# A change to a kernel

A Trainium2 kernel in raw Bass. Each change is traced through the code before it is run; then its result is given, and at the end why.

## The inputs

From the reference program:

~~~python
D_MODEL = 1024
BATCH = 1
SEQ = 4096
DEPTH = 1
DEC_BATCH = 1
DEC_SEQ = 64
PAST_LEN = 4096
CHUNK = 64
RET_HEADS = 4
RET_DK = D_MODEL // 8
RET_DV = D_MODEL // 8
RET_WIDTH = RET_HEADS * RET_DV
ATT_HEAD_DIM = 64
ATT_Q_HEADS = (D_MODEL // 2) // ATT_HEAD_DIM
ATT_KV_HEADS = 2
ATT_GROUP = ATT_Q_HEADS // ATT_KV_HEADS
ATT_WIDTH = ATT_Q_HEADS * ATT_HEAD_DIM
WINDOW = 128
MIX_WIDTH = RET_WIDTH + ATT_WIDTH
IN_WIDTH = (2 * RET_HEADS * RET_DK + RET_HEADS * RET_DV + RET_WIDTH
            + ATT_WIDTH + 2 * ATT_KV_HEADS * ATT_HEAD_DIM + ATT_WIDTH)
ROPE_BASE = 10000.0
NORM_EPS = 1e-6
GN_EPS = 1e-5
kernel_name = "hymba_retention_swa_sink_stream_step"
_drawn_inputs = setup_inputs
def setup_inputs(seed: int = 0) -> dict:
    key = jax.random.key(seed)
    ks = jax.random.split(key, 16)
    f = jnp.float32
    D = D_MODEL
    x_prompt = jax.random.normal(ks[0], (BATCH, SEQ, D), f)
    x_sample = jax.random.normal(ks[1], (DEC_BATCH, DEC_SEQ, D), f)
    c_prompt = jax.random.normal(ks[2], (BATCH, D), f)
    c_sample = jax.random.normal(ks[3], (DEC_BATCH, D), f)
    state_ret = 0.5 * jax.random.normal(ks[4], (DEPTH, DEC_BATCH, RET_HEADS, RET_DK, RET_DV), f)
    cache_k = jax.random.normal(ks[5], (DEPTH, DEC_BATCH, WINDOW, ATT_KV_HEADS, ATT_HEAD_DIM), f)
    cache_v = jax.random.normal(ks[6], (DEPTH, DEC_BATCH, WINDOW, ATT_KV_HEADS, ATT_HEAD_DIM), f)
    norm_g = 1.0 + 0.02 * jax.random.normal(ks[7], (DEPTH, D), f)
    w_ada = 0.5 * jax.random.normal(ks[8], (DEPTH, D, 3 * D), f) * D ** -0.5
    b_ada = 0.01 * jax.random.normal(ks[9], (DEPTH, 3 * D), f)
    w_in = jax.random.normal(ks[10], (DEPTH, D, IN_WIDTH), f) * D ** -0.5
    sink = 0.5 * jax.random.normal(ks[11], (DEPTH, ATT_Q_HEADS), f)
    w_out = jax.random.normal(ks[12], (DEPTH, MIX_WIDTH, D), f) * MIX_WIDTH ** -0.5
    final_g = 1.0 + 0.02 * jax.random.normal(ks[13], (D,), f)
    return {"x_prompt": x_prompt, "x_sample": x_sample, "c_prompt": c_prompt, "c_sample": c_sample,
            "state_ret": state_ret, "cache_k": cache_k, "cache_v": cache_v,
            "norm_g": norm_g, "w_ada": w_ada, "b_ada": b_ada, "w_in": w_in, "sink": sink,
            "w_out": w_out, "final_g": final_g}
def setup_inputs(seed=0):
    import zlib
    import numpy as np
    out = dict(_drawn_inputs(seed))
    spreads = {}
    factors = {'sink': 38.765, 'final_g': 7.524}
    for name, (base, spread) in spreads.items():
        noise = np.random.default_rng([zlib.crc32(name.encode()), seed]).standard_normal(out[name].shape)
        drawn = base * np.exp(spread * noise) if base else spread * noise
        out[name] = __import__('jax').numpy.asarray(drawn.astype(out[name].dtype))
    for name, factor in factors.items():
        out[name] = (out[name] * factor).astype(out[name].dtype)
    return out
~~~

## The kernel

This version passes the check below. Parts that the changes do not touch are left out, as marked.

~~~python
import itertools
from contextlib import ExitStack
import concourse.bass as bass
from concourse import mybir
F32 = mybir.dt.float32
F32R = mybir.dt.float32r
ALU = mybir.AluOpType
ACT = mybir.ActivationFunctionType
P = 128
D = 1024
KC = D // P
SEQ = 4096
NT = SEQ // P
SAMPLE = NT
# ... lines 15 to 28 left out
def build_program(nc, x_prompt, x_sample, c_prompt, c_sample, state_ret, cache_k, cache_v, norm_g, w_ada,
# ... lines 30 to 34 left out
    with ctx:
        def sb(name, shape, dt=F32, where=ctx):
            return where.enter_context(nc.sbuf_tensor(name, shape, dt))
        def sem(name):
            return ctx.enter_context(nc.semaphore(name))
        wh = sb("wh", [P, 4, KC, COLS], F32R)
        wl = sb("wl", [P, 4, KC, COLS], F32R)
        hf = sb("hf", [P, KC, P])
        hh0 = sb("hh0", [P, KC, P], F32R)
# ... lines 44 to 61 left out
        stage4 = sb("stage4", [P, 2048], F32, opening)
        opening.close()
        hh1 = sb("hh1", [P, KC, P], F32R, phase_a)
        hl1 = sb("hl1", [P, KC, P], F32R, phase_a)
# ... lines 66 to 93 left out
        c_wide = k_t[:, 0:KC * 32].rearrange("p (k c) -> p k c", k=KC)
        bias_rows = sb("bias_rows", [P, COLS], F32, phase_a)
        phase_a.close()
        wkvh = sb("wkvh", [P, KC, KV], F32R)
        wkvl = sb("wkvl", [P, KC, KV], F32R)
# ... lines 99 to 114 left out
        yh = sb("yh", [P, KC, P], F32R)
        yl = sb("yl", [P, KC, P], F32R)
# ... lines 117 to 132 left out
        hf_flat = hf[:, 0:4, :].rearrange("p k r -> p (k r)")
        hhs, hls = [hh0, hh1], [hl0, hl1]
        stages = [stage01[:, 0], stage01[:, 1], stage23[:, 0], stage23[:, 1], stage4[:, :]]
        bank = [ctx.enter_context(nc.psum_tensor(f"bank{i}", [P, COLS], F32)) for i in range(8)]
        za0, za1, xb0, xb1, qs_b, ky_b, out_b, upd_b = bank
        swap = xb1
        x_banks = (xb0, xb1), (out_b, upd_b)
        qv_b, kg_b, out0_b, out1_b = bank[0:4]
# ... lines 141 to 147 stand in the diff
        w_hi_done, w_lo_done, gate_rows, gate_stored, b_rows_loaded = (
            sem(n) for n in ("w_hi_done", "w_lo_done", "gate_rows", "gate_stored", "b_rows_loaded"))
        x_loaded, rope_loaded, h_stored, yr_stored = (sem(n) for n in ("x_loaded", "rope_loaded", "h_stored", "yr_stored"))
        ssq_done, rstd_mean, rstd_done, xn_done, x_transposed, h_done, hi_done, lo_done = (
            sem(n) for n in ("ssq_done", "rstd_mean", "rstd_done", "xn_done", "x_transposed", "h_done", "hi_done", "lo_done"))
        za_ready = sem("za_ready")
        zq_read, q_done, qt_done, zk_read, k_done, k_transposed, kt_done = (
            sem(n) for n in ("zq_read", "q_done", "qt_done", "zk_read", "k_done", "k_transposed", "kt_done"))
        q_mul, k_mul = sem("q_mul"), sem("k_mul")
        vdec_done, v_done, rg_tanh, rg_done, s_ready, st_done, out_ready, upd_ready, state_done = (
            sem(n) for n in ("vdec_done", "v_done", "rg_tanh", "rg_done", "s_ready", "st_done", "out_ready",
                             "upd_ready", "state_done"))
        gn_stat_done, gn_mv_done, gn_var_done, gn_rstd_done, gn_done, yr_done = (
            sem(n) for n in ("gn_stat_done", "gn_mv_done", "gn_var_done", "gn_rstd_done", "gn_done", "yr_done"))
        state_out, wide_set = sem("state_out"), sem("wide_set")
        rows_cleared, h_front, hi_front, lo_front = sem("rows_cleared"), sem("h_front"), sem("hi_front"), sem("lo_front")
        fixed_loaded, out_tab_loaded, last_yr_loaded, hb_loaded, yr_loaded, cache_loaded, newer_loaded, older_v_loaded, kv_out = (
            sem(n) for n in ("fixed_loaded", "out_tab_loaded", "last_yr_loaded", "hb_loaded", "yr_loaded", "cache_loaded", "newer_loaded",
                             "older_v_loaded", "kv_out"))
        xb_loaded = [sem(f"xb{u}_loaded") for u in range(2)]
        y_stored = [sem(f"y{u}_stored") for u in range(2)]
        b_set, b_split, bh_hi, zb_ready = (sem(n) for n in ("b_set", "b_split", "bh_hi", "zb_ready"))
        kv_done, aq_done, qk_turned, qk_hi, qk_lo, v_shifted, old_turned = (
            sem(n) for n in ("kv_done", "aq_done", "qk_turned", "qk_hi", "qk_lo", "v_shifted", "old_turned"))
        aqk_stored, aqk_loaded, g_stored, g_loaded = (
            sem(n) for n in ("aqk_stored", "aqk_loaded", "g_stored", "g_loaded"))
        p_stored = [sem(f"p{half}_stored") for half in range(2)]
        p_loaded = [sem(f"p{half}_loaded") for half in range(2)]
        sb_ready, max_done, bias_done, sarg_done, exp_done, pt_done, pv_ready = (
            sem(n) for n in ("sb_ready", "max_done", "bias_done", "sarg_done", "exp_done", "pt_done", "pv_ready"))
        ag_tanh, ag_done, den_done, rden_done, gate_scaled, gate_turned, ya_done, ya_hi, ya_lo = (
            sem(n) for n in ("ag_tanh", "ag_done", "den_done", "rden_done", "gate_scaled", "gate_turned", "ya_done",
                             "ya_hi", "ya_lo"))
        yr_turned, first_masked = sem("yr_turned"), sem("first_masked")
        q_stored, q_loaded, q_turned = sem("q_stored"), sem("q_loaded"), sem("q_turned")
        k_stored, k_loaded = sem("k_stored"), sem("k_loaded")
        xn_stored, xp_loaded, x_turned = sem("xn_stored"), sem("xp_loaded"), sem("x_turned")
        yr_hi, yr_split, o0_ready, o1_ready, o0_read, o1_read, x0_added, x1_added = (
            sem(n) for n in ("yr_hi", "yr_split", "o0_ready", "o1_ready", "o0_read", "o1_read", "x0_added", "x1_added"))
        fsq0_done, fsq_done, fsum_done, fmean_done, frstd_done, fin_done = (
            sem(n) for n in ("fsq0_done", "fsq_done", "fsum_done", "fmean_done", "frstd_done", "fin_done"))
        block = ctx.enter_context(nc.Block())
        def wait(eng, s, value):
            if not (isinstance(value, int) and value <= 0):
                eng.wait_ge(s, value)
        def phase_a_over(eng):
            eng.wait_ge(yr_done, SAMPLE + 1)
            eng.wait_ge(yr_stored, 16 * (SAMPLE + 1))
            eng.wait_ge(state_out, 32)
# ... lines 197 to 201 left out
        w_ada_k = w_ada.rearrange("(p k) n -> p k n", k=KC)
        pieces = [("ada", w_ada_k[:, k, 0:2 * D]) for k in range(KC)]
# ... lines 204 to 214 left out
        for n in range(len(pieces)):
            s = n % 4 if n < N_EARLY else n % 2
            if KC + 4 <= n < KC + 8:
                s = (4, 0, 1, 2)[n - KC - 4]
# ... lines 219 to 222 left out
        split_no = {n: i for i, n in enumerate(split_pieces)}
        ada_no = {n: i for i, n in enumerate(n for n, p in enumerate(pieces) if p[0] in ("ada", "gate"))}
        def stage_view(n):
            ap = stages[slot_of[n]]
            if pieces[n][0] == "ada":
                return ap
            width = {"w": COLS, "gate": D, "kv": KV}[pieces[n][0]]
            return ap.rearrange("p (k n) -> p k n", n=width)
# ... lines 231 to 237 stand in the diff
            before = [m for m in range(n) if slot_of[m] == slot_of[n]]
            if before:
                wait_piece_used(eng, before[-1])
            if isinstance(pieces[n][1], list):
                for g, src in enumerate(pieces[n][1]):
                    eng.dma_start(stage_view(n)[g * HD:(g + 1) * HD], src).then_inc(stage_loaded[slot_of[n]], 16)
            else:
                eng.dma_start(stage_view(n), pieces[n][1]).then_inc(stage_loaded[slot_of[n]], 16)
        def arrived(eng, n):
            eng.wait_ge(stage_loaded[slot_of[n]], 16 * turn_of[n])
        def part_of(n, low):
            if pieces[n][0] == "kv":
                return (wkvl if low else wkvh)[:, :, :]
            g, k = pieces[n][2:]
            return (wl if low else wh)[:, g, k:k + 4, :]
        def free_of_phase_a(eng, n):
            if n > N_EARLY:
                eng.wait_ge(za_ready, 4 * SAMPLE + pieces[n][2] + 1)
        def split_hi(act, n):
            arrived(act, n)
            free_of_phase_a(act, n)
# ... lines 259 to 271 stand in the diff
            for t in range(2 * lead):
                slot(t // 2, t % 2)
            with eng.Fori(lead, NT // 2 - 1) as i:
# ... lines 275 to 284 left out
        def h_of(i, t):
            return (yh, yl) if static(i) and t == 1 else (hh0, hl0)
        def y_of(i, t):
            return (hh0, hl0) if static(i) and t == SAMPLE else (yh, yl)
# ... lines 289 to 299 left out
        def weighed(i, t, c):
            second = kg_b if static(i) and (t == 0 or t >= NT - 1) else out0_b
# ... lines 302 to 304 left out
        def ag_bank(i, t):
            return (out0_b, out1_b)[t] if static(i) and t <= 1 else kg_b
        def static(i):
            return isinstance(i, int)
# ... lines 309 to 311 left out
        def _(sp):
            for c, src in enumerate((c_prompt, c_sample)):
                sp.dma_start(c_in[:, c, :], src.rearrange("b (p k) -> (b p) k", k=KC)).then_inc(c_loaded, 16)
# ... lines 315 to 325 left out
            for n in range(4, FIRST_W + 2):
# ... lines 327 to 329 left out
            for n in range(FIRST_W + 2, FIRST_W + 4):
                load_piece(sp, n)
            sp.wait_ge(h_done, 1)
            sp.wait_ge(h_front, 1)
            sp.dma_start(h_dram[0], hf[:, :, :].rearrange("p k r -> p (k r)")).then_inc(h_stored, 16)
# ... lines 335 to 337 left out
            for n in range(FIRST_W + 4, FIRST_GATE):
                load_piece(sp, n)
            sp.dma_start(decay[:, :], decay_tab).then_inc(decay_loaded, 16)
# ... lines 341 to 345 left out
            def slot(i, u):
                t = 2 * i + u
                if static(i) and t == SAMPLE:
# ... lines 349 to 352 left out
                    sp.dma_start(hf[:, :, :].rearrange("p k r -> p (k r)"), h_dram[0]).then_inc(hb_loaded, 16)
# ... lines 354 to 373 left out
                if not static(i) or t + 1 <= SAMPLE:
                    wait(sp, h_done, t + 2)
                    sp.dma_start(h_dram[t + 1], hf[:, :, :].rearrange("p k r -> p (k r)")).then_inc(h_stored, 16)
                    wait(sp, zk_read, t + 1)
                    sp.dma_start(rope[:, :], rope_tab[t + 1]).then_inc(rope_loaded, 16)
                if static(i) and t == SAMPLE + 1:
                    sp.wait_ge(b_split, 1)
                    sp.dma_start(hf[:, :, :].rearrange("p k r -> p (k r)"), h_dram[1]).then_inc(hb_loaded, 16)
# ... lines 382 to 390 left out
                if static(i) and t < 4:
                    load_piece(sp, FIRST_GATE + t)
# ... lines 393 to 419 left out
            def aqk_out(i, u):
                t = 2 * i + u
                wait(sp, kv_done, t + 1)
# ... lines 423 to 426 left out
                if static(i) and t in (NT - 1, SAMPLE):
                    k_new, v_new = (k_prompt, v_prompt) if t == NT - 1 else (k_sample, v_sample)
                    sp.dma_start(k_new.rearrange("p (b c) -> p b c", b=4), key_rows(slice(0, P))).then_inc(kv_out, 16)
                    sp.dma_start(v_new, v_rows[u][:, :]).then_inc(kv_out, 16)
            def aqk_in(i, u):
                t = 2 * i + u
                wait(sp, aqk_stored, 4 * 16 * (t + 1))
                if static(i) and t in (NT - 1, SAMPLE):
                    sp.wait_ge(kv_out, 32 * (t - NT + 2))
                sp.dma_start(aqk_row[:, :, :].rearrange("p b n -> p (b n)"), aqk_dram[t]).then_inc(aqk_loaded, 16)
# ... lines 437 to 445 left out
            aqk_in(0, 0)
# ... lines 447 to 450 left out
            def slot_b(i, u):
# ... lines 452 to 456 left out
                if not static(i) or 1 <= t < SAMPLE:
                    wait(sp, b_split, t + 1)
                    sp.dma_start(hf[:, :, :].rearrange("p k r -> p (k r)"), h_dram[t + 1]).then_inc(hb_loaded, 16)
                if static(i) and t == SAMPLE:
                    sp.wait_ge(qk_turned, t)
                    sp.dma_start(key_rows(slice(0, HALF)), cache_k[HALF:P, :].rearrange("p (b c) -> p b c", b=4)
# ... lines 463 to 465 left out
                if static(i) and t == SAMPLE + 1:
                    sp.wait_ge(pv_ready, t - 1)
                    for again in range(2):
# ... lines 469 to 479 stand in the diff
                if mid:
                    p_back(*prev, 1)
                    wait(sp, gate_scaled, t)
                    store_blocks(g_dram[t - 1], a_gates[1 - u][:, :].rearrange("p (b n) -> p b n", b=4), g_stored)
                if front and not starting:
                    aqk_in(i, u)
# ... lines 486 to 522 left out
        def _(pool):
# ... lines 524 to 530 left out
            def prep(i, u):
                t = 2 * i + u
                wait(pool, ssq_done, t + 1)
                nc.gpsimd.tensor_tensor(meansq, ssq[:, 0:1], norm_eps, ALU.add).then_inc(rstd_mean, 1)
                wait(pool, rstd_mean, t + 1)
                wait(pool, xn_done, t)
# ... lines 537 to 543 stand in the diff
                    wait(pool, gn_done, t - 1)
                    nc.gpsimd.tensor_tensor(gn_var, gn_mv[:, :, 1], gn_eps, ALU.add).then_inc(gn_var_done, 1)
                    wait(pool, gn_var_done, t)
                    nc.gpsimd.tensor_tensor(gn_rstd, gn_var, neg_half[:, 0:4], ALU.pow).then_inc(gn_rstd_done, 1)
                if static(i) and t == NT - 2:
                    pool.wait_ge(xn_done, NT)
# ... lines 550 to 560 stand in the diff
                nc.gpsimd.tensor_tensor(ak[:, 0, :], zero.to_broadcast([P, P]), zero.to_broadcast([P, P]), ALU.add)
            nc.gpsimd.memset(v_prev[:, :], 0.0).then_inc(b_set, 1)
            def slot_b(i, u):
# ... lines 564 to 581 left out
        def _(act):
# ... lines 583 to 591 left out
            def modulate(i, u, sample=False, chunks=range(KC)):
# ... lines 593 to 600 left out
                if sample:
                    nc.scalar.activation(hf[:, :, 0:HALF], heads(xn[:, :], KC)[:, :, 0:HALF], ACT.Copy)
                for k in chunks:
# ... lines 604 to 608 left out
                    last = nc.scalar.activation(hf[:, k, lo:P], src, ACT.Identity, bias=h_shift[:, k, c:c + 1],
                                                scale=h_scale[:, k, c:c + 1])
                last.then_inc(h_done, 1)
            def split_hb(i, u):
# ... lines 613 to 620 left out
                nc.scalar.activation(h_of(i, t)[0][:, :, :], hf[:, :, :], ACT.Copy).then_inc(bh_hi, 1)
            def slot(i, u):
                t = 2 * i + u
                front = not static(i) or t <= SAMPLE
                back = not static(i) or t >= 1
                nxt = (i + (u + 1) // 2, (u + 1) % 2)
                if not static(i) or t + 1 <= SAMPLE:
                    if not (static(i) and t == 0):
                        square(*nxt)
                    if static(i) and t == 0:
# ... lines 631 to 636 stand in the diff
                    for n in range(B_Q, B_OUT):
                        split_hi(act, n)
                if front:
                    wait(act, vdec_done, t + 1)
                    wait(act, out_ready, t)
                    nc.scalar.activation(v_row[:, :], za0[:, :], ACT.Copy).then_inc(v_done, 1)
# ... lines 643 to 646 left out
                if front:
                    if pe_turns(i, t):
                        wait(act, k_transposed, 2 if t else 1)
                        wait(act, s_ready, t)
                        nc.scalar.activation(k_t[:, :], ky_b[:, :], ACT.Copy).then_inc(kt_done, 1)
                    wait(act, za_ready, 4 * t + 4)
                    wait(act, yr_done, t)
                    nc.scalar.activation(r_gate[:, :], za1[:, :], ACT.Tanh, scale=0.5).then_inc(rg_tanh, 1)
            square(0, 0)
# ... lines 656 to 661 stand in the diff
                split_hi(act, n)
            phase_tiles(act, slot, SAMPLE + 1, lead=3)
# ... lines 664 to 685 left out
            def kv_rows_out(i, u):
# ... lines 687 to 691 left out
                rows = slice(HALF if static(i) and t == SAMPLE else 0, P)
                nc.scalar.activation(key_rows(rows), kg_b[rows, 0:P].rearrange("p (b c) -> p b c", b=4), ACT.Copy)
                nc.scalar.activation(v_of(i, u)[rows, :], kg_b[rows, P:2 * P], ACT.Copy).then_inc(kv_done, 1)
            def aq_rows_out(i, u):
                t = 2 * i + u
                wait(act, zb_ready, 3 * t + 2)
                for g in range(2):
                    last = nc.scalar.activation(aqk_row[:, 2 * g:2 * g + 2, 0:P].rearrange("p e (j c) -> p e j c", j=4),
                                                by_blocks(qv_b[:, g * KV:(g + 1) * KV]), ACT.Copy)
                last.then_inc(aq_done, 1)
            def gate_tanh(i, u):
# ... lines 703 to 705 left out
                for g in range(2):
                    cols = slice(g * KV, (g + 1) * KV)
                    last = nc.scalar.activation(blocked(a_gates[u][:, cols]), by_blocks(ag_bank(i, t)[:, cols]), ACT.Tanh, scale=0.5)
                last.then_inc(ag_tanh, 1)
            def gated_hi(i, t):
# ... lines 711 to 714 left out
                nc.scalar.activation(y_of(i, t - 2)[0][:, 4:8, :].rearrange("p j (i r) -> p j i r", i=4),
                                     g_t[:, :, :, :].rearrange("p i j r -> p j i r"), ACT.Copy).then_inc(ya_hi, 1)
            def queries_hi(i, u):
# ... lines 718 to 720 left out
                for half in range(2):
                    nc.scalar.activation(pair_of(aq_h, half), queries_f(half), ACT.Copy)
                if static(i) and t == SAMPLE:
                    act.wait_ge(old_turned, 1)
                    nc.scalar.activation(ak_h[:, 0, :], old_keys_t, ACT.Copy)
                nc.scalar.activation(key_slots(ak_h, u).rearrange("p s (i r) -> p s i r", i=4),
                                     aqk_f[:, :, 4, :].unsqueeze(1).to_broadcast([P, 1 + u, 4, 32]),
                                     ACT.Copy).then_inc(qk_hi, 1)
# ... lines 729 to 744 left out
            def slot_b(i, u):
# ... lines 746 to 748 left out
                back = not static(i) or 2 <= t <= SAMPLE + 2
# ... lines 750 to 766 left out
                elif not static(i) or t >= 3:
                    squares_of_row()
                if back:
# ... lines 770 to 772 left out
                elif mid:
# ... lines 774 to 792 left out
        def _(dve):
# ... lines 794 to 809 left out
                V.transpose(xn[:, :], xp[:, :]).then_inc(x_turned, 1)
            def split_h(i, u):
# ... lines 812 to 818 stand in the diff
                t = 2 * i + u
                wait(dve, bh_hi, t + 1)
                V.tensor_tensor(h_of(i, t)[1][:, :, :], hf[:, :, :], h_of(i, t)[0][:, :, :].bitcast(F32),
                                ALU.subtract).then_inc(b_split, 1)
# ... lines 823 to 836 left out
            def slot(i, u):
                t = 2 * i + u
                front = not static(i) or t <= SAMPLE
                back = not static(i) or t >= 1
                nxt = (i + (u + 1) // 2, (u + 1) % 2)
                more = not static(i) or t + 1 <= SAMPLE
# ... lines 843 to 846 left out
                if more and not (static(i) and t == 0):
                    normalise(*nxt)
                if back:
                    wait(dve, s_ready, t)
                    wait(dve, out_ready, t - 1)
                    if static(i) and t == 1:
                        dve.wait_ge(decay_loaded, 16)
# ... lines 854 to 865 left out
                if static(i) and t == 0:
                    for n in range(FIRST_W + 4, FIRST_W + 6):
                        split_lo(dve, n)
                if back:
# ... lines 870 to 878 left out
                    for h in range(RH):
                        cols = slice(h * DK, (h + 1) * DK)
# ... lines 881 to 885 left out
                if more and not (static(i) and t == 0):
                    turn_x(*nxt)
                if back:
                    wait(dve, gn_rstd_done, t)
                    wait(dve, yr_stored, 16 * (t - 1))
                    for h in range(RH):
                        cols = slice(h * DK, (h + 1) * DK)
                        last = V.tensor_scalar(r_out[:, cols], out_b[:, cols], gn_mv[:, h, 0:1], gn_rstd[:, h:h + 1],
                                               ALU.subtract, ALU.mult)
# ... lines 895 to 898 left out
                if front:
# ... lines 900 to 903 left out
                    if static(i) and t == 0:
                        split_lo(dve, FIRST_W + 6)
                        dve.wait_ge(tab_loaded, 32)
# ... lines 907 to 912 stand in the diff
                    else:
                        wait(dve, q_loaded, 4 * 16 * t)
                        V.transpose(q_t[:, :], q_row[:, :]).then_inc(q_turned, 1)
                        wait(dve, q_turned, t + 1)
# ... lines 917 to 923 stand in the diff
                    for h in range(RH):
                        V.tensor_scalar(state_s[:, h * DK:(h + 1) * DK], state_s[:, h * DK:(h + 1) * DK],
# ... lines 926 to 937 left out
                if static(i) and t == 4:
                    dve.wait_ge(ada_used, KC + 4)
                    dve.wait_ge(b_rows_loaded, 64)
                    for j in range(4):
                        rows = slice(32 * j, 32 * j + 2)
# ... lines 943 to 945 left out
            dve.wait_ge(ada_used, KC)
# ... lines 947 to 963 left out
            for k in range(KC // 2):
                last = V.tensor_scalar(hf[:, k, :], xb0[:, k * P:(k + 1) * P], h_scale[:, k, 0:1],
                                       h_shift[:, k, 0:1], ALU.mult, ALU.add)
            last.then_inc(h_front, 1)
            front = slice(0, KC // 2)
            dve.wait_ge(h_front, 1)
            V.tensor_copy(hh0[:, front, :], hf[:, front, :]).then_inc(hi_front, 1)
# ... lines 971 to 978 stand in the diff
                split_lo(dve, n)
            normalise(0, 1)
            for n in range(FIRST_W + 2, FIRST_W + 4):
# ... lines 982 to 984 left out
            def row_max(i, u, half):
                t = 2 * i + u
                n = 2 * t + half + 1
                wait(dve, sb_ready, n)
                wait(dve, sarg_done, n - 1)
                for g in range(2):
                    if static(i) and t == 0:
                        for outside in (slice(0, P), slice(3 * HALF, 4 * HALF)):
                            V.tensor_scalar(s_banks[2 * half + g][:, outside], s_banks[2 * half + g][:, outside], 0.0, MASKED,
                                            ALU.mult, ALU.add).then_inc(first_masked, 1)
                        dve.wait_ge(first_masked, 4 * half + 2 * g + 2)
                    m = 4 * half + 2 * g
                    last = V.tensor_reduce(s_max[:, m:m + 2], s_banks[2 * half + g][:, 0:6 * HALF].rearrange("p (c k) -> p c k", c=2),
                                           mybir.AxisListType.X, ALU.max)
                last.then_inc(max_done, 1)
                hs = slice(4 * half, 4 * half + 4)
                wait(dve, max_done, n)
                wait(dve, exp_done, n - 2)
                V.scalar_tensor_tensor(s_bias[:, hs], s_max[:, hs], -SCORE_SCALE, neg_sink[:, hs], ALU.mult,
                                       ALU.min).then_inc(bias_done, 1)
                wait(dve, bias_done, n)
                V.tensor_tensor(sink_arg[:, hs], s_bias[:, hs], neg_sink[:, hs], ALU.subtract).then_inc(sarg_done, 1)
# ... lines 1007 to 1012 left out
            def split_yr(i, u):
                t = 2 * i + u
                last_one = static(i) and t == SAMPLE
                if last_one:
                    dve.wait_ge(last_yr_loaded, 4 * 16)
                    dve.wait_ge(yr_split, t)
# ... lines 1019 to 1021 left out
                turned = hf[:, 4:8, :] if static(i) and t == NT - 1 else yr_f
                V.transpose(turned[:, :, :].rearrange("p k r -> p (k r)"),
                            hf_flat if last_one else yr_in[:, :]).then_inc(yr_turned, 1)
                if static(i) and t == NT - 1:
                    row_max(i + 1, 0, 0)
                    row_max(i + 1, 0, 1)
                wait(dve, yr_turned, t + 1)
                y_hi, y_lo = y_of(i, t)
# ... lines 1030 to 1035 left out
                V.tensor_tensor(y_lo[:, 0:4, :], turned[:, :, :], y_hi[:, 0:4, :].bitcast(F32), ALU.subtract).then_inc(yr_split, 1)
# ... lines 1037 to 1044 left out
            def gated_lo(i, t):
                wait(dve, ya_hi, t - 1)
                wait(dve, o1_ready, t - 2)
                y_hi, y_lo = y_of(i, t - 2)
                V.tensor_tensor(y_lo[:, 4:8, :].rearrange("p j (i r) -> p j i r", i=4), ya,
                                y_hi[:, 4:8, :].rearrange("p j (i r) -> p j i r", i=4).bitcast(F32),
                                ALU.subtract).then_inc(ya_lo, 1)
# ... lines 1052 to 1075 left out
            def turn_queries(t):
                wait(dve, aqk_loaded, 16 * (t + 1))
                wait(dve, qk_hi, t)
                wait(dve, qk_lo, t)
                V.transpose(aqk_f[:, :, :, :].rearrange("p i j r -> p (i j r)"),
                            aqk_row[:, :, :].rearrange("p b n -> p (b n)")).then_inc(qk_turned, 1)
            def queries_lo(i, u):
                t = 2 * i + u
                wait(dve, qk_hi, t + 1)
                for half in range(2):
                    V.tensor_tensor(pair_of(aq_l, half), queries_f(half), pair_of(aq_h, half).bitcast(F32), ALU.subtract)
                if static(i) and t == SAMPLE:
                    dve.wait_ge(old_turned, 1)
                    V.tensor_tensor(ak_l[:, 0, :], old_keys_t, ak_h[:, 0, :].bitcast(F32), ALU.subtract)
                V.tensor_tensor(key_slots(ak_l, u).rearrange("p s (i r) -> p s i r", i=4),
                                aqk_f[:, :, 4, :].unsqueeze(1).to_broadcast([P, 1 + u, 4, 32]),
                                key_slots(ak_h, u).rearrange("p s (i r) -> p s i r", i=4).bitcast(F32),
                                ALU.subtract).then_inc(qk_lo, 1)
# ... lines 1094 to 1098 left out
            def first_out(i, u):
# ... lines 1100 to 1103 left out
                wait(dve, yr_split, t - 1)
                V.tensor_tensor(o_part, out0_b[:, :], out_gate[:, 0:COLS], ALU.mult).then_inc(o0_read, 1)
                wait(dve, xb_loaded[u], 16 * i)
                wait(dve, o0_read, t - 1)
                V.tensor_tensor(xr[:, 0:COLS], xr[:, 0:COLS], o_part, ALU.add).then_inc(x0_added, 1)
            def second_out(i, u):
                t = 2 * i + u
                xr = xts[u]
                wait(dve, o1_ready, t - 1)
                wait(dve, x0_added, t - 1)
                V.tensor_tensor(o_part, out1_b[:, :], out_gate[:, COLS:D], ALU.mult).then_inc(o1_read, 1)
                wait(dve, o1_read, t - 1)
                V.tensor_tensor(xr[:, COLS:D], xr[:, COLS:D], o_part, ALU.add).then_inc(x1_added, 1)
            def first_tiles():
# ... lines 1118 to 1126 left out
                row_max(0, 0, 0)
                row_max(0, 0, 1)
                split_yr(0, 0)
                turn_queries(1)
                scale_gate(1, 1)
                queries_lo(0, 1)
# ... lines 1133 to 1152 stand in the diff
                front = not static(i) or t <= SAMPLE
                mid = not static(i) or 1 <= t <= SAMPLE + 1
                back = not static(i) or 2 <= t <= SAMPLE + 2
# ... lines 1156 to 1161 left out
                if back:
                    gated(i, t)
                if mid and not (static(i) and t == SAMPLE + 1):
                    row_max(*prev, 0)
                    row_max(*prev, 1)
                if back:
# ... lines 1168 to 1173 left out
                if back and not (static(i) and t - 2 >= NT - 1):
# ... lines 1175 to 1193 left out
                if front:
                    turn_queries(t)
                    queries_lo(i, u)
                if back:
# ... lines 1198 to 1204 left out
                    second_out(i, u)
# ... lines 1206 to 1209 left out
        def _(pe):
            mm = nc.tensor.matmul
            def dense(out, xh, xl, weights, part=(0, 1, 2), chunks=range(KC), first=True, last=True):
                w_hi, w_lo = weights
                passes = [(xh, w_hi), (xh, w_lo), (xl, w_hi)]
                for n in part:
                    a, b = passes[n]
                    for k in chunks:
                        ins = mm(out, a[:, k, :], b[:, k, :], start=first and n == part[0] and k == chunks[0],
                                 stop=last and n == part[-1] and k == chunks[-1])
                return ins
            def group(g):
                return wh[:, g], wl[:, g]
            def transpose_x(t):
                pe.wait_ge(xn_done, t + 1)
                for k in range(KC):
# ... lines 1226 to 1230 left out
            for k in range(KC):
# ... lines 1232 to 1234 left out
                for j in range(4):
                    last = mm(out_b[32 * j:32 * j + 32, :], c_wide[:, k, :], stages[slot_of[k]][:, j * COLS:(j + 1) * COLS],
                              start=k == 0, stop=k == KC - 1, tile_position=(0, 32 * j))
# ... lines 1238 to 1242 left out
            def dense_first(out, g):
                if g == 0:
                    pe.wait_ge(w_hi_done, 1)
                    pe.wait_ge(hi_front, 1)
                    dense(out, hh0, hl0, group(0), part=(0,), chunks=range(4), last=False)
                    pe.wait_ge(lo_front, 1)
                    dense(out, hh0, hl0, group(0), part=(2,), chunks=range(4), first=False, last=False)
                    pe.wait_ge(w_hi_done, 2)
                    pe.wait_ge(hi_done, 1)
                    dense(out, hh0, hl0, group(0), part=(0,), chunks=range(4, 8), first=False, last=False)
# ... lines 1253 to 1266 stand in the diff
                wait(pe, b_split, t + 1)
# ... lines 1268 to 1275 stand in the diff
            def slot(i, u):
                t = 2 * i + u
                front = not static(i) or t <= SAMPLE
                back = not static(i) or t >= 1
                first = static(i) and t == 0
                h_hi, h_lo = hhs[u], hls[u]
                if front:
                    if first:
                        dense_first(za0[:, :], 0).then_inc(za_ready, 1)
                    else:
                        wait(pe, lo_done, t + 1)
                        wait(pe, v_done, t)
                        dense(za0[:, :], h_hi, h_lo, group(0)).then_inc(za_ready, 1)
                if back:
# ... lines 1290 to 1292 left out
                    for h in range(RH):
                        c = slice(h * DK, (h + 1) * DK)
# ... lines 1295 to 1298 left out
                    for h in range(RH):
                        c = slice(h * DK, (h + 1) * DK)
# ... lines 1301 to 1304 left out
                    for h in range(RH):
                        c = slice(h * DK, (h + 1) * DK)
# ... lines 1307 to 1310 left out
                if static(i) and t == SAMPLE + 1:
                    dense_kv(0, 0)
                    pe.wait_ge(w_lo_done, split_no[B_GATE - 1] + 1)
                    pe.wait_ge(v_done, SAMPLE + 1)
                    dense(qv_b[:, :], hh0, hl0, group(0)).then_inc(zb_ready, 1)
                    pe.wait_ge(w_lo_done, split_no[B_OUT - 1] + 1)
                    dense(ag_bank(0, 0)[:, :], hh0, hl0, group(1)).then_inc(zb_ready, 1)
                if first:
                    transpose_x(1)
                if front:
# ... lines 1321 to 1323 left out
                    else:
                        dense(za1[:, :], h_hi, h_lo, group(1)).then_inc(za_ready, 1)
                    if pe_turns(i, t):
                        wait(pe, q_done, t + 1)
                        wait(pe, st_done, t)
                        for h in range(RH):
                            c = slice(h * DK, (h + 1) * DK)
# ... lines 1331 to 1335 left out
                    else:
                        dense(za0[:, :], h_hi, h_lo, group(2)).then_inc(za_ready, 1)
                if front:
                    wait(pe, zk_read, t + 1)
                    early, late = ((0, 2), (1,)) if first else ((0, 1), (2,))
                    if first:
                        pe.wait_ge(w_hi_done, 8)
                    dense(za1[:, :], h_hi, h_lo, group(3), part=early, last=False)
                    if pe_turns(i, t):
                        wait(pe, k_done, t + 1)
                        for h in range(RH):
                            c = slice(h * DK, (h + 1) * DK)
                            last = nc.tensor.transpose(ky_b[:, c], k_row[:, c], ident[:, :])
# ... lines 1349 to 1355 stand in the diff
                        n = FIRST_GATE + s
                        arrived(pe, n)
                        for kk in range(2):
                            for j in range(4):
                                last = mm(xb0[32 * j:32 * j + 2, 0:KV], c_silu[:, 2 * s + kk, :],
                                          stage_view(n)[:, kk, j * KV:(j + 1) * KV], start=s == 0 and kk == 0,
# ... lines 1362 to 1364 left out
            def scores(i, u):
                t = 2 * i + u
                if static(i) and t == 0:
                    pe.wait_ge(b_set, 2)
                wait(pe, qk_hi, t + 1)
                wait(pe, qk_lo, t + 1)
                for half in range(2):
                    wait(pe, exp_done, 2 * (t - 1) + half + 1)
                    for c in range(2):
                        for n, (q, k) in enumerate(((aq_h, ak_h), (aq_h, ak_l), (aq_l, ak_h))):
                            for g in range(2):
                                rows = slice(g * HD, (g + 1) * HD)
                                last = mm(s_banks[2 * half + g][:, c * 3 * HALF:(c + 1) * 3 * HALF],
                                          q[rows, 2 * half + c, :],
                                          window(k, rows, u, c), start=n == 0, stop=n == 2, tile_position=(g * HD, 0))
                    last.then_inc(sb_ready, 1)
            def weigh(i, u):
# ... lines 1382 to 1387 left out
                wait(pe, kv_done, t + 1)
                wait(pe, ag_done, SAMPLE + 1 if static(i) and t == NT - 1 else t + 1)
                wait(pe, o0_read, t)
# ... lines 1391 to 1393 left out
                for c in range(2):
                    v = newer if c else v_prev
                    for g in range(2):
                        cols = slice(g * HD, (g + 1) * HD)
                        mm(weighed(i, t, c)[cols, :], v[:, cols], p_t[:, :, g, 2 * c, :], start=True, stop=False,
                           tile_position=(0, g * HD))
                for g in range(2):
                    cols = slice(g * HD, (g + 1) * HD)
                    for c in range(2):
                        rows = slice(c * HALF, (c + 1) * HALF)
# ... lines 1404 to 1407 left out
            def first_tiles():
                dense_kv(0, 1)
                pe.wait_ge(aq_done, 1)
                dense(qv_b[:, :], *h_of(0, 1), group(0)).then_inc(zb_ready, 1)
                dense(ag_bank(0, 1)[:, :], *h_of(0, 1), group(1)).then_inc(zb_ready, 1)
                scores(0, 0)
# ... lines 1414 to 1425 stand in the diff
                weigh(0, 0)
                pe.wait_ge(ya_done, 1)
                dense(kg_b[:, :], *h_of(1, 2), group(1)).then_inc(zb_ready, 1)
                pe.wait_ge(ya_hi, 1)
                pe.wait_ge(ya_lo, 1)
                dense(out0_b[:, :], *y, group(2), chunks=range(4, 8), first=False).then_inc(o0_ready, 1)
                dense(out1_b[:, :], *y, group(3), chunks=range(4, 8), first=False).then_inc(o1_ready, 1)
                dense_kv(1, 1)
                weigh(0, 1)
            def slot_b(i, u):
# ... lines 1436 to 1438 left out
                back = not static(i) or 2 <= t <= SAMPLE + 2
# ... lines 1440 to 1444 left out
                if mid and not (static(i) and t == SAMPLE + 1):
                    scores(*prev)
                if front:
# ... lines 1448 to 1451 left out
                    dense(qv_b[:, :], *h_of(i, t), group(0)).then_inc(zb_ready, 1)
                    wait(pe, kv_done, t + 1)
                    dense(kg_b[:, :], *h_of(i, t), group(1)).then_inc(zb_ready, 1)
                if back:
                    y = y_of(i, t - 2)
                    wait(pe, yr_split, t - 1)
                    if not (static(i) and t > SAMPLE):
                        wait(pe, ya_hi, t - 1)
                        wait(pe, ya_lo, t - 1)
                        wait(pe, o0_read, t - 2)
                        dense(out0_b[:, :], *y, group(2)).then_inc(o0_ready, 1)
                        wait(pe, o1_read, t - 2)
                        if static(i) and t == SAMPLE:
                            dense(out1_b[:, :], *y, group(3), part=(0, 1), last=False)
                            scores(i, u)
                            dense(out1_b[:, :], *y, group(3), part=(2,), first=False).then_inc(o1_ready, 1)
# ... lines 1468 to 1475 stand in the diff
                        wait(pe, ya_lo, t - 1)
                        dense(out0_b[:, :], *y, group(2), chunks=range(4, 8), first=False).then_inc(o0_ready, 1)
                        dense(out1_b[:, :], *y, group(3), chunks=range(4, 8), first=False).then_inc(o1_ready, 1)
                if mid:
# ... lines 1480 to 1485 stand in the diff
    import numpy as np
    f = np.float32
# ... lines 1488 to 1532 left out
~~~

## The check

Each version is built for the chip and then run in the instruction-level simulator with its race detector on. The run must end, and the outputs must be finite and agree with the reference within bounds. A version can fail by a data race, a semaphore race, a deadlock, NaN or inf, wrong values, a read of memory that it has not written, or a refusal by the build. The simulator fills memory that was never written with NaN and refuses most reads of bytes that still belong to an earlier tile. The race detector takes semaphore waits and drains, with what follows from them, as order. Queue order serves between TensorE's matmuls and transposes, except in the row-tile case below; on another engine it does not order a compute instruction's write after an earlier compute instruction's read, whatever the distance. It also counts as data races, when nothing orders them, two engines on one PSUM bank and 32-partition quadrant, reads included; two matmuls from different row tiles of one tiling mode into one bank and quadrant; and two Pool instructions in which different Q7 cores both read or both write the same 16 partitions, the cores being counted from each operand's start partition. A wait on an engine's compute instruction covers its earlier compute instructions. Most reads of SBUF or PSUM bytes last written under another tensor's name are refused, padding included.

## Change 1, to the kernel above

~~~diff
--- before.py
+++ after.py
@@ -141,7 +141,7 @@
         s_banks = bank[4:8]
         c_loaded, mod_loaded, tab_loaded, state_loaded = (sem(n) for n in ("c_loaded", "mod_loaded", "tab_loaded", "state_loaded"))
         stage_loaded = [sem(f"stage{n}_loaded") for n in range(5)]
-        w_rest_done, decay_loaded = sem("w_rest_done"), sem("decay_loaded")
+        decay_loaded = sem("decay_loaded")
         c_tanh, c_ready, const_set, ada_used, mod_rows_out, mod_transposed, mod_ready = (
             sem(n) for n in ("c_tanh", "c_ready", "const_set", "ada_used", "mod_rows_out",
                              "mod_transposed", "mod_ready"))
@@ -231,7 +231,6 @@
         def wait_piece_used(eng, n):
             if n in split_no:
                 eng.wait_ge(w_lo_done, split_no[n] + 1)
-                eng.wait_ge(w_rest_done, min(split_no[n] + 1, 8))
             else:
                 eng.wait_ge(ada_used, ada_no[n] + 1)
         def load_piece(eng, n):
@@ -259,13 +258,8 @@
             nc.scalar.activation(part_of(n, False), stage_view(n), ACT.Copy).then_inc(w_hi_done, 1)
         def split_lo(dve, n):
             dve.wait_ge(w_hi_done, split_no[n] + 1)
-            own = slice(0, 3) if n < FIRST_GATE else slice(None)
-            nc.vector.tensor_tensor(part_of(n, True)[:, own, :], stage_view(n)[:, own, :], part_of(n, False)[:, own, :].bitcast(F32),
+            nc.vector.tensor_tensor(part_of(n, True), stage_view(n), part_of(n, False).bitcast(F32),
                                     ALU.subtract).then_inc(w_lo_done, 1)
-        def split_rest(pool, n):
-            pool.wait_ge(w_hi_done, split_no[n] + 1)
-            nc.gpsimd.tensor_tensor(part_of(n, True)[:, 3:4, :], stage_view(n)[:, 3:4, :], part_of(n, False)[:, 3:4, :].bitcast(F32),
-                                    ALU.subtract).then_inc(w_rest_done, 1)
         FIRST_W, FIRST_GATE = KC, KC + 8
         B_KV, B_Q, B_GATE, B_OUT, B_OUT_LATE = N_EARLY, N_EARLY + 1, N_EARLY + 3, N_EARLY + 5, N_EARLY + 7
         def phase_tiles(eng, slot, last, lead=1):
@@ -469,11 +463,14 @@
                         sp.dma_start(v_prev[HALF * again:HALF * (again + 1), :], cache_v[0:HALF, :]).then_inc(older_v_loaded, 16)
                 if starting:
                     aqk_out(i, u)
-                    aqk_in(i, u)
+                    if t == 1:
+                        aqk_in(i, u)
                 if mid:
                     for half in range(2):
                         wait(sp, exp_done, 2 * (t - 1) + half + 1)
                         store_blocks(p_dram[2 * (t - 1) + half], p_in[:, half], p_stored[half])
+                    if starting and t == 2:
+                        aqk_in(i, u)
                     p_back(*prev, 0)
                 if front and not starting:
                     aqk_out(i, u)
@@ -537,7 +534,7 @@
                 nc.gpsimd.tensor_tensor(rstd, meansq, neg_half[:, 0:1], ALU.pow).then_inc(rstd_done, 1)
             def slot(i, u):
                 t = 2 * i + u
-                if not static(i) or 1 <= t < SAMPLE:
+                if not static(i) or t + 1 <= SAMPLE:
                     prep(i + (u + 1) // 2, (u + 1) % 2)
                 if not static(i) or t >= 1:
                     wait(pool, gn_mv_done, t)
@@ -550,11 +547,6 @@
                     nc.gpsimd.memset(xt0[0:HALF, :], 0.0).then_inc(b_set, 1)
             pool.wait_ge(const_set, 2)
             prep(0, 0)
-            for n in range(FIRST_W, FIRST_W + 2):
-                split_rest(pool, n)
-            prep(0, 1)
-            for n in range(FIRST_W + 2, FIRST_GATE):
-                split_rest(pool, n)
             phase_tiles(pool, slot, SAMPLE + 1, lead=3)
             pool.wait_ge(out_ready, SAMPLE + 1)
             for ak in (ak_h, ak_l):
@@ -631,6 +623,10 @@
                         for n in range(FIRST_W + 4, FIRST_GATE):
                             split_hi(act, n)
                     modulate(*nxt, sample=static(i) and t + 1 == SAMPLE)
+                    if static(i) and t == 0:
+                        act.wait_ge(h_done, 2)
+                        wait_piece_used(act, FIRST_W + 4)
+                        nc.scalar.activation(hh1[:, :, :], hf[:, :, :], ACT.Copy).then_inc(hi_done, 1)
                 if static(i) and t == NT - 2:
                     split_hi(act, B_KV)
                 if static(i) and t == SAMPLE:
@@ -656,6 +652,8 @@
             split_hi(act, FIRST_W)
             act.wait_ge(mod_ready, 1)
             modulate(0, 0, chunks=range(KC // 2, KC))
+            act.wait_ge(h_done, 1)
+            nc.scalar.activation(hh0[:, KC // 2:KC, :], hf[:, KC // 2:KC, :], ACT.Copy).then_inc(hi_done, 1)
             split_hi(act, FIRST_W + 1)
             square(0, 1)
             for n in range(FIRST_W + 2, FIRST_W + 4):
@@ -812,7 +810,8 @@
                 t = 2 * i + u
                 wait(dve, h_done, t + 1)
                 wait(dve, za_ready, 4 * (t - 1))
-                V.tensor_copy(hhs[u][:, :, :], hf[:, :, :]).then_inc(hi_done, 1)
+                if not (static(i) and t == 1):
+                    V.tensor_copy(hhs[u][:, :, :], hf[:, :, :]).then_inc(hi_done, 1)
                 wait(dve, hi_done, t + 1)
                 V.tensor_tensor(hls[u][:, :, :], hf[:, :, :], hhs[u][:, :, :].bitcast(F32), ALU.subtract).then_inc(lo_done, 1)
             def split_hb(i, u):
@@ -907,6 +906,8 @@
                         decayed_values(0)
                         split_lo(dve, FIRST_W + 7)
                     wait(dve, out_ready, t)
+                    if static(i) and t == 0:
+                        split_h(0, 1)
                     if pe_turns(i, t):
                         wait(dve, q_turned, t + 1)
                         V.tensor_tensor(q_t[:, :], qs_b[:, :], qdec[:, :], ALU.mult).then_inc(qt_done, 1)
@@ -917,7 +918,7 @@
                         V.tensor_tensor(q_t[:, :], q_t[:, :], qdec[:, :], ALU.mult).then_inc(qt_done, 1)
                 if static(i) and t == NT - 2:
                     split_lo(dve, B_KV)
-                if more:
+                if more and not (static(i) and t == 0):
                     split_h(*nxt)
                 if static(i) and t == 0:
                     dve.wait_ge(state_loaded, 16)
@@ -971,8 +972,6 @@
             dve.wait_ge(hi_front, 1)
             V.tensor_tensor(hl0[:, front, :], hf[:, front, :], hh0[:, front, :].bitcast(F32), ALU.subtract).then_inc(lo_front, 1)
             back = slice(KC // 2, KC)
-            dve.wait_ge(h_done, 1)
-            V.tensor_copy(hh0[:, back, :], hf[:, back, :]).then_inc(hi_done, 1)
             dve.wait_ge(hi_done, 1)
             V.tensor_tensor(hl0[:, back, :], hf[:, back, :], hh0[:, back, :].bitcast(F32), ALU.subtract).then_inc(lo_done, 1)
             for n in range(FIRST_W, FIRST_W + 2):
@@ -1133,20 +1132,20 @@
                 turn_p(0, 0, 0)
                 row_max(0, 1, 0)
                 turn_p(0, 0, 1)
+                row_max(0, 1, 1)
                 turn_gate(1, 1)
-                row_max(0, 1, 1)
                 gated(1, 2)
                 gated_lo(1, 2)
-                turn_queries(2)
                 scale_gate(2, 0)
                 gate_of(1, 0)
+                turn_queries(2)
                 split_hb(1, 1)
-                queries_lo(1, 0)
                 dve.wait_ge(out_tab_loaded, 32)
                 first_out(1, 0)
-                second_out(1, 0)
                 turn_p(0, 1, 0)
                 turn_p(0, 1, 1)
+                queries_lo(1, 0)
+                second_out(1, 0)
                 turn_gate(2, 0)
             def slot_b(i, u):
                 t = 2 * i + u
@@ -1253,14 +1252,12 @@
                     pe.wait_ge(lo_done, 1)
                     dense(out, hh0, hl0, group(0), part=(2,), chunks=range(4, 8), first=False, last=False)
                     pe.wait_ge(w_lo_done, 2)
-                    pe.wait_ge(w_rest_done, 2)
                     return dense(out, hh0, hl0, group(0), part=(1,), first=False)
                 pe.wait_ge(w_hi_done, 2 * g + 2)
                 dense(out, hh0, hl0, group(g), part=(0,), last=False)
                 pe.wait_ge(lo_done, 1)
                 dense(out, hh0, hl0, group(g), part=(2,), first=False, last=False)
                 pe.wait_ge(w_lo_done, 2 * g + 2)
-                pe.wait_ge(w_rest_done, 2 * g + 2)
                 return dense(out, hh0, hl0, group(g), part=(1,), first=False)
             def dense_kv(i, u):
                 t = 2 * i + u
@@ -1268,8 +1265,8 @@
                 if static(i) and t == 0:
                     pe.wait_ge(w_lo_done, split_no[B_KV] + 1)
                     pe.wait_ge(rg_done, SAMPLE + 1)
-                elif static(i) and t == 2:
-                    pe.wait_ge(kv_done, 2)
+                elif static(i) and t in (1, 2):
+                    pe.wait_ge(kv_done, t)
                 else:
                     wait(pe, ag_done, t)
                 dense(kg_b[:, 0:KV], *h_of(i, t), (wkvh, wkvl)).then_inc(zb_ready, 1)
@@ -1349,7 +1346,6 @@
                         last.then_inc(k_transposed, 1)
                     if first:
                         pe.wait_ge(w_lo_done, 8)
-                        pe.wait_ge(w_rest_done, 8)
                     dense(za1[:, :], h_hi, h_lo, group(3), part=late, first=False).then_inc(za_ready, 1)
                 if static(i) and t == 4:
                     for s in range(4):
@@ -1414,12 +1410,12 @@
                 dense_kv(1, 0)
                 pe.wait_ge(aq_done, 2)
                 dense(qv_b[:, :], *h_of(1, 2), group(0)).then_inc(zb_ready, 1)
-                scores(0, 1)
                 y = y_of(1, 0)
                 pe.wait_ge(w_lo_done, len(split_pieces))
                 pe.wait_ge(yr_split, 1)
                 pe.wait_ge(ag_done, 2)
                 dense(out0_b[:, :], *y, group(2), chunks=range(4), last=False)
+                scores(0, 1)
                 dense(out1_b[:, :], *y, group(3), chunks=range(4), last=False)
                 pe.wait_ge(aq_done, 3)
                 pe.wait_ge(kv_done, 3)
@@ -1468,8 +1464,9 @@
                         else:
                             dense(out1_b[:, :], *y, group(3)).then_inc(o1_ready, 1)
                     else:
-                        wait(pe, o0_read, t - 2)
-                        dense(out0_b[:, :], *y, group(2), chunks=range(4), last=False)
+                        if t == SAMPLE + 1:
+                            pe.wait_ge(o0_read, t - 2)
+                            dense(out0_b[:, :], *y, group(2), chunks=range(4), last=False)
                         wait(pe, o1_read, t - 2)
                         dense(out1_b[:, :], *y, group(3), chunks=range(4), last=False)
                         wait(pe, ya_hi, t - 1)
@@ -1480,6 +1477,9 @@
                     wait(pe, aq_done, t + 1 if front else t)
                     if not front:
                         wait(pe, ya_done, t - 1)
+                        pe.wait_ge(yr_split, SAMPLE + 1)
+                        pe.wait_ge(o0_read, SAMPLE)
+                        dense(out0_b[:, :], *y_of(i, SAMPLE), group(2), chunks=range(4), last=False)
                     weigh(*prev)
             phase_tiles(pe, slot_b, SAMPLE + 2, lead=2)
 def tables():
~~~

### Trace

1. Hunks in order.
- The semaphore `w_rest_done` goes, with its wait in `wait_piece_used`.
- `split_lo` now covers all of wl on DVE, and Pool's `split_rest` is deleted.
- SP: `aqk_in(1,0)` moves behind the exp waits and p stores of tile 1.
- Pool: prep(0,1) moves into slot 0.
- ACT: gains the hh1 copy in slot 0 and the upper half of the hh0 copy. Both increment `hi_done`.
- DVE: split_h(0,1) moves ahead of q_t and loses its copy. The hh0 back copy is gone.
- DVE `first_tiles` is reordered: row_max, turn_queries(2), queries_lo(1,0), second_out.
- PE: w_rest waits go. dense_kv at t=1 waits `kv_done` 1 instead of `ag_done` 1.
- PE: scores(0,1) moves behind the first half of out0_b.
- PE: the first half of the sample tile's out0_b moves from t=34 into t=33, before `weigh`.

2. Is wl complete for every reader? Pieces 8 to 15 were 3 rows on DVE plus 1 on Pool. Now `V.tensor_tensor(part_of(n, True), stage_view(n), ...)` covers all 4 rows. PE waits `w_lo_done` at 2, 2g+2 and 8, which now stand for whole pieces. SP reuses a stage only after `split_no[n] + 1`. No Pool access to stage or wl remains, so the deleted waits guarded nothing else visible.

3. Pool prep. At t=0 the call is prep(0,1), with waits `ssq_done` 2 and `xn_done` 1. square(0,1) is in ACT's prologue, and the first normalisation precedes everything. DVE's prologue normalise(0,1) needs `rstd_done` 2, which Pool gives in slot 0 without any DVE work from the slots. Tile t+1 is prepared for each t from 0 to 31, once each. No cycle.

4. Back half of hh0. ACT issues modulate, `act.wait_ge(h_done, 1)`, the copy of chunks 4 to 7, and `hi_done` 1. DVE waits `hi_done` 1, then subtracts. The ACT read of its own hf output has its semaphore wait. PE waits `hi_done` 1 and `lo_done` 1. Both operands are SBUF and legal for ACT.

5. hh1 may lie over stage4, which closed with `opening`. Piece 12 has slot 4 by `(4, 0, 1, 2)[n - KC - 4]`. ACT waits `wait_piece_used(act, FIRST_W + 4)`, that is `w_lo_done` 5. DVE's split of piece 12 follows `w_hi_done` 5, so ACT's own earlier read and DVE's read are both ordered before the write. Then DVE writes hl1 after `hi_done` 2, which inherits the same order. hh1 and hl1 take 4096 bytes each per partition, together the 8192 bytes of stage4. Any other tensors of `opening` would be in unseen lines.

6. Can that new wait hang? ACT in slot 0 issues split_hi for 12 to 15, modulate(0,1), then waits `w_lo_done` 5. DVE issues split_lo 12 and 13 before split_h(0,1), and these two themselves wait only for `w_hi_done` 5 and 6, already issued. modulate(0,1) needs the transpose of x tile 1, which PE issues right after group 0. DVE reaches split_h(0,1) after split_lo 14 and 15 and decayed_values(0). PE's group 2 needs only `w_lo_done` 6. ACT's v copy waits `vdec_done` 1, given before split_h. The chain has no loop.

7. Does `hi_done` race with two incrementing engines? Values 1 and 2 come from ACT in order. Value 3 comes from DVE's split_h(1,0), after DVE itself waited for 2. Each wait has one possible set of increments. split_h(0,1) is called once, since the later call carries `more and not (static(i) and t == 0)`.

8. dense_kv at t=1 writes kg_b columns 0 to 255. ag_bank(0,0) is out0_b, so the visible reader of kg_b for tile 0 is kv_rows_out, covered by `kv_done` 1. The gate reads of out0_b and out1_b are covered later by `ag_done` 2, before the out0_b matmul.

9. scores(0,1) now stands behind `w_lo_done` at its final count, `yr_split` 1 and `ag_done` 2. Does DVE provide these before row_max(0,1,0), which needs `sb_ready` 3? split_yr(0,0) is printed before it. The printed DVE calls from row_max(0,0,0) through the end contain no split_lo and no gate_of for tile 1, so those belong to earlier work. The out0_b group stays open while the scores use banks 4 to 7, a different set of banks, so no zero region meets it.

10. aqk_in(1,0) on SP now waits `exp_done` 3 and 4. row_max(0,1,0) and row_max(0,1,1) precede turn_queries(2) on DVE, so their inputs to exp do not depend on the load. The hb load of tile 3 needs `b_split` 3, whose split precedes, since only split_hb(1,1) is printed later. The remaining question is ACT: if it issued queries_hi(1,0) before the second exp of tile 1, or before gate_tanh of tile 2, it would wait for `qk_turned` 3 and close a cycle. ACT's order for these tiles is in unseen lines; nothing printed shows such an order.

11. Reordered DVE buffers. turn_queries(2) keeps waits `qk_hi` 2 and `qk_lo` 2 on aqk_f. queries_lo(1,0) waits `qk_hi` 3. p_back of tile 1 follows aqk_in on SP and needs nothing from queries_lo, so turn_p(0,1,·) may come first. second_out rewrites o_part only after `x0_added` 1. PE's weigh(0,1) needs `o0_read` 1, from first_out, still before turn_p.

12. Tail, t=33 on PE. The back block finishes out0_b for tile 31 (`o0_ready` 32). Then mid waits `ya_done` 32, `yr_split` 33 and `o0_read` 32, and starts out0_b for tile 32 from (hh0, hl0). weigh(32) already waited `o0_read` 32, so only `yr_split` 33 is new. `weighed` gives kg_b for c=1 at t>=31, so the open out0_b group is not overwritten there; c=0's bank is unseen, with `aq_done` before weigh pointing to qv_b.

13. Would `yr_split` 33 hang? It would if split_yr(32) followed gated(34), which needs weigh(32). split_yr(31) holds row_max of tile 32 and the scores of 32 are issued at t=32, which places split_yr one slot behind, hence split_yr(32) at t=33. Its exact line is unseen. At t=34 the second half uses first=False and start was set once.

14. Weighing: every visible new read has a producer and a wait. The riskiest new access is ACT's write of hh1 over stage4, closed by `wait_piece_used(act, FIRST_W + 4)`. The residual risk is a deadlock from unseen ACT or DVE order in steps 10 and 13. No printed line produces a fault, so the forecast is a pass.

Verdict before the run: it passes the check (chance of passing: 79 in 100).

### Result

The version passed the check.

## Why change 1 passed

A near version failed with a data race:

~~~text
RaceCondition: Single-core race (core 0)
WRITE(hh1) without proper synchronization with prior op READ(stage4) which is DVE instruction #27, but this WRITE is only synchronized with DVE instructions through #22.
Prior Instruction I-2318 : DVE TensorTensor wait:S[w_hi_done]>=5 out=[dt.float32r@wl_set+8192:[[16384, 128], [1, 2048]]] in=[dt.float32@stage4_set:[[2048, 128], [1, 2048]], dt.float32@wh_set+8192:[[16384, 128], [1, 2048]]] op=AluOpType.subtract  update:S[w_lo_done]++1
[cut]
~~~

From that version to this one:

~~~diff
--- before.py
+++ after.py
@@ -626,4 +626,5 @@
                     if static(i) and t == 0:
                         act.wait_ge(h_done, 2)
+                        wait_piece_used(act, FIRST_W + 4)
                         nc.scalar.activation(hh1[:, :, :], hf[:, :, :], ACT.Copy).then_inc(hi_done, 1)
                 if static(i) and t == NT - 2:
~~~

The place most easily broken is ACT's new write of `hh1`. `stage4` was freed by `opening.close()`, and `hh1` and `hl1` (4096 bytes each per partition) are allocated next. The message shows that `hh1` meets the 8192 bytes of `stage4`; that the pair covers them exactly rests on left-out lines. Piece 12 still sits in `stage4` when slot 0 begins, and DVE's `split_lo` reads it there.

In the near version ACT waited only `h_done` 2. ACT raises `h_done` itself after a chain that reaches DVE only through earlier work such as the normalising of tile 1. The message says so: DVE is covered through #22, while the reader of `stage4`, I-2318, is #27. It waits `w_hi_done` 5 and writes at element 8192 of wl, group 2: piece 12.

`wait_piece_used(act, FIRST_W + 4)` becomes a wait for `w_lo_done` 5, which that very instruction raises. ACT's own read of piece 12 is covered as well, since DVE waited `w_hi_done` 5 first. DVE writes `hl1` after `hi_done` 2 and inherits the order.

The deciding rule is the message's: a write needs proper synchronization with an earlier read of the same bytes, and the check takes only semaphore waits and drains, with what follows from them, as that order here. The overview page in the Trainium skill likewise states that engines run in parallel unless a semaphore stands between them. A hang is avoided because nothing that DVE issues up to the splits of pieces 12 and 13 waits for ACT's copy, and these splits themselves wait only for `w_hi_done` 5 and 6.

On a chip. No chip run of this version is shown, and a pass in the simulator leaves that open.

The trace in hindsight. The forecast was right. Step 5 decided it: it placed `hh1` over `stage4`, named piece 12 and its `w_lo_done` 5, and the near version's message confirms that overlap and that reader. Step 6 showed that the new wait cannot close a cycle. Step 10 left ACT's order around `queries_hi(1,0)` open, and step 13 inferred where split_yr(32) stands from left-out lines; the completed run settles both as free of deadlock. Steps 3, 9 and 12 also leaned on left-out lines: the body of `normalise`, the source of `ag_done` 2, and the bank for c=0.

To carry over. When a write moves to another engine and its buffer is allocated over a released staging buffer, list the last readers and writers of the old buffer on every engine and check that semaphore waits or drains, with what follows from them, order the new write after each, directly or through a chain.
